# A change to a kernel

A Trainium2 kernel in raw Bass. Each change is traced through the code before it is run; then its result is given, and at the end why.

## The inputs

From the reference program:

~~~python
D_MODEL = 1024
BATCH = 1
SEQ = 256
DEPTH = 2
CHUNK = 64
D_POOL = D_MODEL // 4
POOL_WINDOWS = (2, 4, 8, 16)
N_POOL_GROUPS = len(POOL_WINDOWS)
POOL_GROUP = D_POOL // N_POOL_GROUPS
D_GMLP = 3 * D_MODEL // 8
GMLP_HEADS = 4
GMLP_HEAD_DIM = D_GMLP // GMLP_HEADS
GMLP_BLOCK = 128
D_CONV = D_MODEL - D_POOL - D_GMLP
CONV_WIDTH = 31
D_MIX = D_POOL + D_GMLP + D_CONV
D_IN = D_POOL + 2 * D_GMLP + 2 * D_CONV
D_FF = 2816
N_EXPERTS = 8
TOP_K = 2
D_FF_EXPERT = 3584
N_DENSE = (DEPTH + 1) // 2
N_MOE = DEPTH // 2
EPS = 1e-6
HEAD_DIM = 64
SWA_Q_HEADS = 8
SWA_KV_HEADS = 2
SWA_G = SWA_Q_HEADS // SWA_KV_HEADS
DSA_Q_HEADS = 8
DSA_KV_HEADS = 1
DSA_G = DSA_Q_HEADS // DSA_KV_HEADS
IDX_HEADS = 8
IDX_DIM = 32
TOPK_MAX = 256
WINDOW = 128
BLOCK = 128
ROPE_THETA = 10000.0
PLE_DIM = 256
MIX_WIDTH = (SWA_Q_HEADS + DSA_Q_HEADS) * HEAD_DIM
D_FF_2 = -(-(8 * D_MODEL) // (3 * 256)) * 256
DN_ALPHA = (2 * DEPTH) ** 0.25
DN_BETA = (8 * DEPTH) ** -0.25
LN_EPS = 1e-5
def setup_inputs(seed=0):
    out = dict(first_inputs(seed))
    for name, value in second_inputs(seed + 1).items():
        if name != "x":
            out[name + "_2"] = value
    return out
def setup_inputs(seed=0):
    import zlib
    import numpy as np
    out = dict(_drawn_inputs(seed))
    spreads = {}
    factors = {'attn_sinks_2': 8.0, 'idx_k_g_2': 8.0, 'idx_k_b_2': 8.0}
    for name, (base, spread) in spreads.items():
        noise = np.random.default_rng([zlib.crc32(name.encode()), seed]).standard_normal(out[name].shape)
        drawn = base * np.exp(spread * noise) if base else spread * noise
        out[name] = __import__('jax').numpy.asarray(drawn.astype(out[name].dtype))
    for name, factor in factors.items():
        out[name] = (out[name] * factor).astype(out[name].dtype)
    return out
~~~

## The kernel

This version passes the check below. Parts that the changes do not touch are left out, as marked.

~~~python
from contextlib import ExitStack
import numpy as np
import concourse.bass as bass
from concourse import mybir
P128 = 128
SEQ, D = 256, 1024
NB = SEQ // P128
KT = D // P128
DEPTH = 2
D_POOL, D_GM, D_CONV = 256, 384, 384
WINDOWS = (2, 4, 8, 16)
GROUP = D_POOL // len(WINDOWS)
GM_HEADS = 4
GM_HD = D_GM // GM_HEADS
CHUNK = 64
TAPS = 31
D_IN = D_POOL + 2 * D_GM + 2 * D_CONV
U0, V0 = D_POOL, D_POOL + D_GM
CV0, CG0 = V0 + D_GM, V0 + D_GM + D_CONV
D_FF, D_FF_E, EXPERTS = 2816, 3584, 8
EPS, LN_EPS = 1e-6, 1e-5
HD, Q_HEADS = 64, 8
IDX_HEADS, IDX_DIM = 8, 32
PLE = 256
TOPK = 64
ALPHA = (2 * DEPTH) ** 0.25
# ... lines 27 to 38 left out
R_N1, R_N2, R_DWB, R_LNG, R_LNB, R_PWB, R_PSC, R_DW = 0, 2, 4, 6, 8, 10, 12, 14
R_GMB = R_DW + DEPTH * TAPS
ROWS = R_GMB + DEPTH * GM_HEADS
def shape_constants():
    f32 = np.float32
    s = np.arange(SEQ)
    band = np.zeros((SEQ, len(WINDOWS), SEQ), f32)
    for g, w in enumerate(WINDOWS):
        inside = (s[:, None] <= s[None, :]) & (s[None, :] - s[:, None] < w)
        band[:, g] = inside / np.minimum(s + 1, w)[None, :].astype(f32) - np.eye(SEQ)
# ... lines 49 to 51 left out
    masks = np.stack([np.concatenate([older, causal], 1),
                      np.concatenate([np.zeros_like(causal), causal], 1)], 1).astype(f32)
    freq = np.concatenate([
        f32(10000.0) ** (-np.arange(h, dtype=f32) / f32(h)) for h in (HD // 2, IDX_DIM // 2)]).astype(f32)
    e = np.arange(EXPERTS)
    lower = (e[None, :] < e[:, None]).astype(f32).reshape(1, -1)
    moe = np.stack([i[:, None] < i[None, :], np.ones((P128, P128)), np.broadcast_to(i[None, :], (P128, P128))], 1).astype(f32)
    return {"c_ident": np.eye(P128, dtype=f32), "c_band": band, "c_masks": masks,
            "c_freq": freq.reshape(1, -1), "c_lower": lower, "c_moe": moe}
def build_program(nc, T):
# ... lines 62 to 66 left out
    with ctx:
        def sb(name, shape, dt=f32):
            return ctx.enter_context(nc.sbuf_tensor(name, shape, dt))
        def sem(name):
            return ctx.enter_context(nc.semaphore(name))
        def sb_rounded(name, shape):
            start = -(-nc.sbuf_base // 32) * 32
            wide = sb(name, shape)
            return wide, nc.alloc_sbuf_tensor_at(name + "_rounded", shape, f32r, offset=start)
        ident = sb("ident", [128, 128])
        band = sb("band", [128, NB, 4, SEQ])
        masks = sb("masks", [128, 2, 256])
        freq = sb("freq", [128, 48])
        lower = sb("lower", [128, EXPERTS, EXPERTS])
        parc = sb("parc", [128, KT, ROWS])
        router = sb("router", [128, KT, EXPERTS])
        poolw = sb("poolw", [128, DEPTH, 2, 128])
        wst = sb("wst", [128, DEPTH, GM_HEADS, 128])
        gmg = sb("gmg", [128, DEPTH, D_GM])
        sink = sb("sink", [128, DEPTH, Q_HEADS])
        ikg = sb("ikg", [128, DEPTH, IDX_DIM])
        ikb = sb("ikb", [128, DEPTH, IDX_DIM])
        pin = sb("pin", [128, NB, PLE])
        lnp = sb("lnp", [128, DEPTH, 4, D])
        lni = sb("lni", [128, 3, D])
        X = sb("X", [128, NB, D])
# ... lines 93 to 106 left out
        posi = sb("posi", [128, NB], mybir.dt.int32)
        SCR, SCRr = sb_rounded("SCR", [128, 16600])
        ps = ctx.enter_context(nc.psum_tensor("ps", [128, 8, 512], f32))
# ... lines 110 to 134 left out
        at = [0]
        def scr(n):
            at[0] += n
            assert at[0] <= 16600
            return SCR[:, at[0] - n:at[0]]
        def scr_r(n):
            at[0] += n
            return SCRr[:, at[0] - n:at[0]]
        Pm = scr(2 * D_IN).rearrange("p (b n) -> p b n", b=2)
        GH = scr(2 * D_CONV).rearrange("p (b n) -> p b n", b=2)
        CT = scr(3 * (SEQ + TAPS - 1)).rearrange("p (t n) -> p t n", t=3)
        ACC = scr(3 * SEQ).rearrange("p (t n) -> p t n", t=3)
        CN = scr(2 * D_CONV).rearrange("p (b n) -> p b n", b=2)
        HC = scr(3 * SEQ).rearrange("p (t n) -> p t n", t=3)
        GV = scr(2 * D_GM).rearrange("p (b n) -> p b n", b=2)
        YB = scr(2 * D_GM).rearrange("p (b n) -> p b n", b=2)
        YT = scr(2 * SEQ).rearrange("p (t n) -> p t n", t=2)
        MT = scr(KT * SEQ).rearrange("p (t n) -> p t n", t=KT)
        at[0] = 0
        par = scr(D)
        wsr = scr(DEPTH * GM_HEADS * 128).rearrange("p (l h n) -> p l h n", l=DEPTH, h=GM_HEADS)
        at[0] = 15360
        ang = scr(2 * 48).rearrange("p (b n) -> p b n", b=2)
        turn = scr(2 * 2 * 48).rearrange("p (c b n) -> p c b n", c=2, b=2)
        arg = scr(2 * 2 * 48).rearrange("p (c b n) -> p c b n", c=2, b=2)
        trig = scr(2 * 2 * 48).rearrange("p (c b n) -> p c b n", c=2, b=2)
        at[0] = 0
        UH, UL = [None, None], [None, None]
        for h in range(2):
            UH[h], UL[h] = scr_r(2048), scr_r(2048)
        DH, DL = scr_r(2048), scr_r(2048)
        XGH, XGL = (scr_r(KT * P128).rearrange("p (k n) -> p k n", k=KT) for _ in range(2))
        aTl = scr_r(2 * 2 * SEQ).rearrange("p (c f n) -> p c f n", c=2, f=2)
        xh = XNr[:, :, :].rearrange("p b n -> p (b n)").rearrange("p (k n) -> p k n", k=KT)
        xl = hTr[:, :, :]
        at[0] = 0
        OA, OD = scr(4096), scr(2048)
# ... lines 172 to 176 left out
        bandf = band[:, :, :, :].rearrange("p b w t -> p (b w t)")
# ... lines 178 to 182 left out
        at[0] = 0
        P2 = scr(2 * IN2).rearrange("p (b n) -> p b n", b=2)
        region = at[0]
# ... lines 186 to 189 left out
        at[0] = region
# ... lines 191 to 193 left out
        pt_om = at[0]
        PT = scr(2048).rearrange("p (k h q) -> p k h q", k=2, h=8)
        OM = scr(2048).rearrange("p (b n) -> p b n", b=2)
        at[0] = pt_om
# ... lines 198 to 201 left out
        at[0] = pt_om + 4096
# ... lines 203 to 207 left out
        at[0] = 12288
        SGP, PLEO = scr(2048), scr(2048)
        RL = XN[:, :, :].rearrange("p b n -> p (b n)")
        ident_loaded, x_loaded, par_loaded, mixer_loaded, attn_loaded, ln_loaded, pin_loaded = (
            sem(n) for n in ("ident_loaded", "x_loaded", "par_loaded", "mixer_loaded", "attn_loaded", "ln_loaded",
                             "pin_loaded"))
        zeroed = sem("zeroed")
# ... lines 215 to 218 left out
        par_psum, parc_ready, wst_psum, wst_ready = sem("par_psum"), sem("parc_ready"), sem("wst_psum"), sem("wst_ready")
        args_ready, trig_ready, rope_tables = sem("args_ready"), sem("trig_ready"), sem("rope_tables")
        std_ready, xn_ready, hT_psum, hT_ready = sem("std_ready"), sem("xn_ready"), sem("hT_psum"), sem("hT_ready")
        proj_psum, proj_evac = sem("proj_psum"), sem("proj_evac")
# ... lines 223 to 253 left out
        class Chain:
# ... lines 255 to 264 left out
            def enter(self, turn, per):
                self.outer.append((self.base, self.n))
                self.base, self.n = (self.base + self.n) + turn * per, 0
            def leave(self, per, turns):
                assert self.n == per, (self.n, per)
                self.base, self.n = self.outer.pop()
                self.n += per * turns
# ... lines 272 to 284 left out
        def _(sp):
            def cut(w, e, r0, rows, c0, n):
                return w[bass.ds(e, 1), bass.ds(r0, rows), bass.ds(c0, n)].rearrange("o (k p) n -> p (o k) n", p=128)
            def columns(slot, w, e, c0, n):
                dst = ringA[:, slot, 0:KT * n].rearrange("p (k n) -> p k n", k=KT)
                sp.dma_start(dst, cut(w, e, 0, D, c0, n)).then_inc(A_loaded[slot], 32)
            def gate_up(slot, wg, wu, e, cg, cu):
                dst = ringA[:, slot, :].rearrange("p (k u n) -> p k u n", k=KT, u=2)
                sp.dma_start(dst[:, :, 0, :], cut(wg, e, 0, D, cg, FN)).then_inc(A_loaded[slot], 16)
                sp.dma_start(dst[:, :, 1, :], cut(wu, e, 0, D, cu, FN)).then_inc(A_loaded[slot], 16)
            def rows(slot, w, e, r0):
                dst = ringD[:, slot, :].rearrange("p (k n) -> p k n", k=2)
                sp.dma_start(dst, cut(w, e, r0, FN, 0, D)).then_inc(D_loaded[slot], 16)
            def step_weights(wg, wu, wd, e, up0, s0, y, j):
                sp.wait_ge(u_ready[1], s0 + y - 1)
                gate_up(j, wg, wu, e, y * FN, y * FN + up0)
                down_rows(wd, e, s0, y - 2, (j + 1) % 2)
            def down_rows(wd, e, s0, y, slot):
                wait(sp, d_ready, s0 + y - 1)
                rows(slot, wd, e, y * FN)
            def feed_forward(wg, wu, wd, e, up0, s0, n):
                gate_up(1, wg, wu, e, FN, up0 + FN)
                step_weights(wg, wu, wd, e, up0, s0, 2, 0)
                step_weights(wg, wu, wd, e, up0, s0, 3, 1)
                with sp.Fori(2, n // 2) as i:
                    for j in range(2):
                        step_weights(wg, wu, wd, e, up0, s0, 2 * i + j, j)
                if n % 2:
# ... lines 313 to 319 stand in the diff
                        sp.wait_ge(proj_psum, 4 * l + c - 1)
                    elif l:
                        sp.wait_ge(u_ready[1], STEPS)
                    columns(c % 2, T["w_in"], l, D_IN - C1 * (c + 1), C1)
                if l:
                    sp.wait_ge(d_ready, STEPS)
                sp.dma_start(ringD[:, 0, 0:3 * D_CONV].rearrange("p (k n) -> p k n", k=3),
                             cut(T["conv_pw_w"], l, 0, D_CONV, 0, D_CONV)).then_inc(D_loaded[0], 16)
                for n in range(2):
                    sp.wait_ge(proj_psum, 4 * l + n + 3)
                    columns(n, T["w_out"], l, 512 * n, 512)
                if l == 0:
                    sp.wait_ge(mix_psum, 1)
                    gate_up(0, T["ffn_wg"], T["ffn_wu"], 0, 0, 0)
                    sp.wait_ge(mix_psum, 2)
                    feed_forward(T["ffn_wg"], T["ffn_wu"], T["ffn_wd"], 0, 0, 0, STEPS)
            EG, EU, ED = T["moe_wg"], T["moe_wu"], T["moe_wd"]
            sp.wait_ge(mix_psum, 3)
            gate_up(0, EG, EU, 0, 0, 0)
            sp.wait_ge(mix_psum, 4)
            gate_up(1, EG, EU, 0, FN, FN)
            def further_steps(e, s0):
                with sp.Fori(0, STEPS_E // 2 - 1) as i:
# ... lines 343 to 345 left out
            with sp.Fori(1, EXPERTS) as e:
                s0 = MOE_STEP0 + STEPS_E * e
                for j in range(2):
                    sp.wait_ge(u_ready[1], s0 + j - 1)
# ... lines 350 to 354 left out
            def second_block(r, e):
                with sp.Fori(0, STEPS_E) as i:
                    sp.wait_ge(ov_free, STEPS_E * r + i + 1)
                    dst = OA.rearrange("p (k u n) -> p k u n", k=KT, u=2)
                    sp.dma_start(dst[:, :, 0, :], cut(EG, e, 0, D, i * FN, FN)).then_inc(ov_loaded, 16)
                    sp.dma_start(dst[:, :, 1, :], cut(EU, e, 0, D, i * FN, FN)).then_inc(ov_loaded, 16)
                    sp.dma_start(OD.rearrange("p (k n) -> p k n", k=2), cut(ED, e, i * FN, FN, 0, D)).then_inc(ov_loaded, 16)
            overflowing(sp, second_block)
            with sp.Fori(0, DEPTH) as l:
                q = l + 2
                s0 = B2_STEP0 + STEPS * l
                sp.wait_ge(u_ready[1], s0)
                for c in range(4):
                    if c >= 2:
                        sp.wait_ge(proj_psum, 4 * q + c - 1)
                    columns(c % 2, T["w_in_2"], l, C2 * c, C2)
                sp.wait_ge(d_ready, s0)
                rows(0, T["w_pp_2"], l, 0)
                sp.dma_start(pin[:, :, :], T["p_2"][bass.ds(l, 1), 0, :, :].rearrange("o (b p) n -> p (o b) n", p=128)
                             ).then_inc(pin_loaded, 16)
                for n in range(2):
                    sp.wait_ge(proj_psum, 4 * q + n + 3)
                    columns(n, T["w_o_2"], l, 512 * n, 512)
                for n in range(2):
                    sp.wait_ge(mix_psum, 2 * q + n + 1)
                    columns(n, T["w_pg_2"], l, 512 * n, 512)
                sp.wait_ge(pg_psum, 2 * l + 1)
                gate_up(0, T["w_gu_2"], T["w_gu_2"], l, 0, D_FF)
                sp.wait_ge(pp_psum, l + 1)
                feed_forward(T["w_gu_2"], T["w_gu_2"], T["w_down_2"], l, D_FF, s0, STEPS)
            sp.wait_ge(xln_ready, 1 + 2 * DEPTH)
            sp.dma_start(T["out"].rearrange("o (b p) d -> p (o b) d", p=128), X[:, :, :]).then_inc(stored, 16)
            sp.wait_ge(stored, 16)
        @block.tensor
        def _(pe):
            mm = nc.tensor.matmul
            def tr(out, in_, n=128):
                return nc.tensor.transpose(out, in_, ident[0:n, 0:n])
            def slotA(slot, n):
                return ringA[:, slot, 0:KT * n].rearrange("p (k n) -> p k n", k=KT)
            def to_features(t, src):
                for k in range(KT):
                    for b in range(NB):
                        c = (k % 2) * SEQ + b * 128
                        m = tr(ps[:, k // 2, c:c + 128], src[:, b, k * 128:(k + 1) * 128])
# ... lines 400 to 437 left out
            def turn_act(s, par_, blocks=NB):
                pe.wait_ge(act_ready, s + 1)
                for f in range(2):
                    for b in range(blocks):
                        c = f * SEQ + b * 128
                        m = tr(ps[:, 2 * par_, c:c + 128], am[:, par_, b, f * 128:(f + 1) * 128])
                m.then_inc(aT_psum, 1)
            def down(s, par_, first=False, last=False, blocks=NB):
                pe.wait_ge(aT_ready, s + 1)
                pe.wait_ge(d_ready, s + 1)
                for f in range(2):
                    for n in range(2):
                        for b in range(blocks):
                            lhs = [part[:, par_, f, b * 128:(b + 1) * 128] for part in (aT, aTl)]
                            m = parts(ps[:, 4 + 2 * b + n, :], slice(1024 * f + 512 * n, 1024 * f + 512 * n + 512), lhs,
                                      (DH, DL), first and f == 0, last and f == 1)
                m.then_inc(down_done, 1)
            pe.wait_ge(ident_loaded, 16)
            pe.wait_ge(par_loaded, 16 * 9)
# ... lines 457 to 469 stand in the diff
                up(s0, 0, False)
                up(s0 + 1, 1, False)
                turn_act(s0, 0)
                up(s0 + 2, 0)
                turn_act(s0 + 1, 1)
                down(s0, 0, first=True)
                with pe.Fori(0, (n - 3) // 2) as i:
                    s = s0 + 2 * i + 3
                    up(s, 1)
                    turn_act(s - 1, 0)
                    down(s - 2, 1)
                    up(s + 1, 0)
                    turn_act(s, 1)
                    down(s - 1, 0)
                s = s0 + n
                turn_act(s - 1, 0)
                down(s - 2, 1)
                down(s - 1, 0, last=True)
            a_base = [(0, 0), (9, 8)]
            for l in range(DEPTH):
                pe.wait_ge(xn_ready, 2 * (2 * l + 1))
                to_features(2 * l, XN)
# ... lines 492 to 497 stand in the diff
                        c = (t % 2) * SEQ + b * 128
                        m = tr(ps[:, t // 2, c:c + 128], GH[:, b, t * 128:(t + 1) * 128])
# ... lines 500 to 505 stand in the diff
                               band[:, b, 2 * g:2 * g + 2, :], start=(b == 0), stop=(b == NB - 1))
                m.then_inc(pool1_psum, 1)
                pe.wait_ge(gv_ready, l + 1)
                for b in range(NB):
                    for h in range(GM_HEADS):
                        m = mm(ps[:, 4 + b, h * GM_HD:(h + 1) * GM_HD], wst[:, l, h, :],
                               GV[:, b, h * GM_HD:(h + 1) * GM_HD], start=True, stop=True)
                m.then_inc(z_psum, 1)
                pe.wait_ge(yt_ready, 4 * (l + 1))
                for g in range(2):
                    m = mm(ps[:, 2, g * SEQ:(g + 1) * SEQ], poolw[:, l, g, :], YT[:, g, :], start=True, stop=True)
                m.then_inc(pool2_psum, 1)
                pe.wait_ge(yb_ready, l + 1)
                for t in range(3):
                    for b in range(NB):
                        c = (t % 2) * SEQ + b * 128
                        m = tr(ps[:, 6 + t // 2, c:c + 128], YB[:, b, t * 128:(t + 1) * 128])
# ... lines 523 to 527 left out
                for b in range(NB):
                    for t in range(3):
                        m = tr(ps[:, b, t * 128:(t + 1) * 128], ACC[:, t, b * 128:(b + 1) * 128])
                m.then_inc(cl_psum, 1)
                pe.wait_ge(cn_ready, l + 1)
                for t in range(3):
                    for b in range(NB):
                        c = (t % 2) * SEQ + b * 128
                        m = tr(ps[:, 2 + t // 2, c:c + 128], CN[:, b, t * 128:(t + 1) * 128])
# ... lines 537 to 539 left out
                pw = ringD[:, 0, 0:3 * D_CONV].rearrange("p (k n) -> p k n", k=3)
# ... lines 541 to 552 left out
            pe.wait_ge(attn_loaded, 16 * 8)
            for b in range(NB):
                for k in range(KT):
                    m = mm(ps[:, 4, b * EXPERTS:(b + 1) * EXPERTS], hT[:, k, b * 128:(b + 1) * 128], router[:, k, :],
# ... lines 557 to 575 left out
            def turn_gates(src, done):
                for b in range(NB):
                    m = tr(ps[:, 1, b * 128:(b + 1) * 128], src[:, b, :])
# ... lines 579 to 635 left out
            def second_block(r, e):
# ... lines 637 to 641 left out
                with pe.Fori(0, STEPS_E) as i:
# ... lines 643 to 649 left out
                    for f in range(2):
                        m = tr(ps[:, 2, f * 128:(f + 1) * 128], am[:, 0, 0, f * 128:(f + 1) * 128])
# ... lines 652 to 661 left out
            with pe.Fori(0, DEPTH) as l:
# ... lines 663 to 665 left out
                to_features(2 * l + 4, X)
# ... lines 667 to 672 left out
                for t in range(14):
                    for b in range(NB):
                        c = (t % 2) * SEQ + b * 128
                        m = tr(ps[:, t // 2, c:c + 128], flat[t][:, b].rearrange("p u d -> p (u d)"))
# ... lines 677 to 680 left out
                for b in range(NB):
# ... lines 682 to 703 left out
                    for kind, S, expd, vcol in ((0, Sswa, swa_exp, lambda h: VA + HD * (h // 4)),
# ... lines 705 to 707 left out
                        for g in range(2 * (b + 1)):
# ... lines 709 to 711 left out
                            for h in range(h0, h0 + 4):
                                m = tr(ps[:, 4 + g % 2, (h - h0) * 128:(h - h0 + 1) * 128],
# ... lines 714 to 723 left out
                for t in range(KT):
                    for b in range(NB):
                        c = (t % 2) * SEQ + b * 128
                        m = tr(ps[:, t // 2, c:c + 128], OM[:, b, t * 128:(t + 1) * 128])
# ... lines 728 to 734 left out
                for k in range(2):
                    for b in range(NB):
                        c = k * SEQ + b * 128
                        m = tr(ps[:, 0, c:c + 128], pin[:, b, k * 128:(k + 1) * 128])
# ... lines 739 to 741 left out
                to_features(2 * l + 5, X)
# ... lines 743 to 755 left out
        def _(pool):
            TTn = nc.gpsimd.tensor_tensor
            nc.gpsimd.memset(par, 0.0).then_inc(zeroed, 1)
            nc.gpsimd.memset(poolw[:, :, :, :], 0.0).then_inc(zeroed, 1)
            nc.gpsimd.memset(CT[:, :, 0:TAPS - 1], 0.0).then_inc(zeroed, 1)
            nc.gpsimd.memset(wst[:, :, :, 0:64], 0.0).then_inc(zeroed, 1)
            nc.gpsimd.memset(eps1, EPS).then_inc(zeroed, 1)
            nc.gpsimd.memset(eps2, LN_EPS).then_inc(zeroed, 1)
            pool.wait_ge(mixer_loaded, 16 * 5)
            for l in range(DEPTH):
                if l:
                    pool.wait_ge(x_ready, 2 * l)
                    nc.gpsimd.memset(CT[:, :, 0:TAPS - 1], 0.0).then_inc(zeroed, 1)
                pool.wait_ge(gn_ready, 2 * (l + 1))
                TTn(GV, GV, gmg[:, l, :].unsqueeze(1).broadcast_to([128, NB, D_GM]), ALU.mult).then_inc(gv_ready, 1)
# ... lines 771 to 776 left out
            with pool.Fori(0, DEPTH) as l:
# ... lines 778 to 780 left out
                def over(table, n, d):
                    return table[:, :, :].unsqueeze(2).broadcast_to([128, NB, n, d])
                TTn(RQI, heads(QI, 8, 32), over(cosI, 8, 32), ALU.mult).then_inc(cos_part, 1)
                TTn(RQ[:, :, 0:8, :], heads(QA, 8, HD), over(cosA, 8, HD), ALU.mult).then_inc(cos_part, 1)
                TTn(RQ[:, :, 8:16, :], heads(QB, 8, HD), over(cosA, 8, HD), ALU.mult).then_inc(cos_part, 1)
                for k, c0 in ((0, KA), (1, KA + HD), (2, KB)):
                    TTn(RK[:, :, k, :, :], P2[:, :, c0:c0 + HD].unsqueeze(2).broadcast_to([128, NB, 2, HD]),
                        over(cosA, 2, HD), ALU.mult).then_inc(cos_part, 1)
        @block.scalar
        def _(act):
            fn = nc.scalar.activation
            chain = Chain(act, act_chain)
            def load(dst, src, s):
                act.dma_start(dst, src).then_inc(s, 16)
# ... lines 795 to 821 stand in the diff
                chain.wait()
                fn(std, ss, ACT.Sqrt, scale=1.0 / D, bias=eps1).then_inc(std_ready, 1)
            def features(t, gain):
                for k in range(4):
                    act.wait_ge(hT_psum, 4 * t + k // 2 + 1)
                    src = ps[:, k // 2, (k % 2) * SEQ:(k % 2 + 1) * SEQ]
                    fn(hT[:, k, :], src, ACT.Copy, scale=1.0 if gain is None else gain(k)).then_inc(hT_ready, 1)
            def silu(s, par_, blocks):
                act.wait_ge(gu_psum, s + 1)
                wait(act, act_ready, s - 1)
                fn(sil[:, par_, 0:blocks, :], ps[:, 2 * par_:2 * par_ + blocks, 0:FN], ACT.Silu).then_inc(silu_ready, 1)
            def split_up(s, par_, use, h):
                if h == 0:
                    act.wait_ge(A_loaded[par_], 32 * use)
                wait(act, (u0_used, gu_psum)[h], s)
                fn(UH[h], ringA[:, par_, 2048 * h:2048 * h + 2048], ACT.Copy).then_inc(u_hi[h], 1)
            def split_down(s, par_, use):
# ... lines 839 to 841 left out
                fn(DH, ringD[:, slot, :], ACT.Copy).then_inc(d_hi, 1)
            def split_act(s, par_, blocks=NB):
                act.wait_ge(aT_psum, s + 1)
                wait(act, down_done, s - 1)
                fn(aT[:, par_, :, 0:128 * blocks],
                   ps[:, 2 * par_, :].rearrange("p (f n) -> p f n", f=2)[:, :, 0:128 * blocks], ACT.Copy).then_inc(aT_hi, 1)
# ... lines 848 to 859 left out
            def split_stream(t, turn):
                for h in range(2):
                    act.wait_ge(hT_ready, 8 * t + 8)
                    fn(xh[:, 4 * h:4 * h + 4, :], hT[:, 4 * h:4 * h + 4, :], ACT.Copy).then_inc(xs_hi, 1)
# ... lines 864 to 876 left out
            def tokens_out(e):
                act.wait_ge(xg_psum, e + 1)
                for h in range(2):
                    fn(XGH[:, 4 * h:4 * h + 4, :].rearrange("p k n -> p (k n)"), ps[:, 6 + h, :],
                       ACT.Copy).then_inc(xg_hi, 1)
            def output_out(s):
                act.wait_ge(down_done, s)
                fn(YE.rearrange("p (n c) -> p n c", n=2), ps[:, 4:6, :], ACT.Copy).then_inc(ye_ready, 1)
            def expert(e, s, first=False, last=False):
# ... lines 886 to 888 left out
                    step(s + 2 * i + 1, 1, a0 + i + 2, d1 + i + 1, 1)
                step(s, 0, a1 + 1, None if first else d0, 1)
                step(s + 1, 1, a0 + 2, d1 + 1, 1)
                if not first:
                    output_out(s)
                pair(1)
                act.wait_ge(gt_psum, e + 1)
                fn(GT, ps[:, 1, 0:SEQ], ACT.Copy).then_inc(gt_ready, 1)
                with act.Fori(2, STEPS_E // 2 - 1) as i:
                    pair(i)
                i = STEPS_E // 2 - 1
                step(s + 2 * i, 0, a1 + i + 1, d0 + i, 1)
                step(s + 2 * i + 1, 1, None if last else a0 + i + 2, d1 + i + 1, 1, None if last else lambda: tokens_out(e + 1))
# ... lines 902 to 918 stand in the diff
                    act.wait_ge(x_ready, 2)
                    rms(2)
                features(2 * l, lambda k: parc[:, k, R_N1 + l:R_N1 + l + 1])
                def cols(c):
# ... lines 923 to 928 stand in the diff
                evac_proj(l, 2, cols(2))
                act.wait_ge(proj_evac, 4 * l + 3)
                for b in range(NB):
                    chain.then(fn(GV[:, b, :], Pm[:, b, V0:V0 + D_GM], ACT.Square, accum_out=gm_ss[:, b:b + 1]))
                chain.wait()
                fn(gm_std, gm_ss, ACT.Sqrt, scale=1.0 / D_GM, bias=eps1).then_inc(gm_std_ready, 1)
                act.wait_ge(gluT_psum, l + 1)
                fn(CT[:, 0:2, TAPS - 1:], ps[:, 0, :].rearrange("p (t n) -> p t n", t=2), ACT.Copy).then_inc(ct_ready, 1)
                fn(CT[:, 2, TAPS - 1:], ps[:, 1, 0:SEQ], ACT.Copy).then_inc(ct_ready, 1)
                act.wait_ge(gm_rstd_ready, l + 1)
                for b in range(NB):
                    fn(GV[:, b, :], Pm[:, b, V0:V0 + D_GM], ACT.Copy, scale=gm_rstd[:, b:b + 1]).then_inc(gn_ready, 1)
                evac_proj(l, 3, cols(3))
                act.wait_ge(pool1_psum, l + 1)
                for g in range(2):
                    for h in range(2):
# ... lines 945 to 950 stand in the diff
                        load(lnp[:, :, k, :], rep(T[n]), ln_loaded)
                else:
                    load(bandf[:, 0:3 * P128].rearrange("p (k n) -> p k n", k=3), T["c_moe"], moe_loaded)
                    load(gain2, rep(T["norm2_g"][l]), moe_loaded)
                act.wait_ge(z_psum, l + 1)
                for b in range(NB):
                    for h in range(GM_HEADS):
                        c = slice(h * GM_HD, (h + 1) * GM_HD)
                        r = R_GMB + l * GM_HEADS + h
                        fn(YB[:, b, c], ps[:, 4 + b, c], ACT.Identity, bias=parc[:, 0, r:r + 1]).then_inc(zb_ready, 1)
                act.wait_ge(pool2_psum, l + 1)
                for g in range(2):
                    fn(MT[:, g, :], ps[:, 2, g * SEQ:(g + 1) * SEQ], ACT.Copy,
                       scale=parc[:, g, R_PSC + l:R_PSC + l + 1]).then_inc(mt_ready, 1)
                act.wait_ge(ybT_psum, l + 1)
                fn(MT[:, 2:4, :], ps[:, 6, :].rearrange("p (t n) -> p t n", t=2), ACT.Copy).then_inc(mt_ready, 1)
                fn(MT[:, 4, :], ps[:, 7, 0:SEQ], ACT.Copy).then_inc(mt_ready, 1)
# ... lines 968 to 970 left out
                for t in range(3):
                    fn(HC[:, t, :], ps[:, 2 + t // 2, (t % 2) * SEQ:(t % 2 + 1) * SEQ], ACT.Silu,
                       scale=parc[:, t, R_LNG + l:R_LNG + l + 1], bias=parc[:, t, R_LNB + l:R_LNB + l + 1]).then_inc(hc_ready, 1)
                act.wait_ge(pw_psum, l + 1)
                for d in range(3):
                    fn(MT[:, 5 + d, :], ps[:, d // 2, (d % 2) * SEQ:(d % 2 + 1) * SEQ], ACT.Identity,
                       bias=parc[:, d, R_PWB + l:R_PWB + l + 1]).then_inc(mt_ready, 1)
# ... lines 978 to 982 left out
                features(2 * l + 1, lambda k: parc[:, k, R_N2 + l:R_N2 + l + 1])
# ... lines 984 to 999 left out
            def second_block(r, e):
                act.wait_ge(ov_xg_psum, 2 * r + 2)
                fn(OX.rearrange("p (c k) n -> p c (k n)", c=2), ps[:, 6:8, :], ACT.Copy).then_inc(ov_xg, 1)
                fn(GT, ps[:, 1, 0:SEQ], ACT.Copy).then_inc(ov_xg, 1)
                with act.Fori(0, STEPS_E) as i:
# ... lines 1005 to 1008 left out
                    fn(OT, ps[:, 2, 0:256].rearrange("p (f n) -> p f n", f=2), ACT.Copy).then_inc(ov_aT, 1)
# ... lines 1010 to 1016 left out
            with act.Fori(0, DEPTH) as l:
# ... lines 1018 to 1022 left out
                for i in range(0, 7, 2):
                    act.wait_ge(qkT_psum, 7 * l + i + 1)
                    fn(TT[:, 2 * i:2 * i + 2, :].rearrange("p t n -> p (t n)"), ps[:, i, :], ACT.Copy).then_inc(qkT_act, 1)
                for b in range(NB):
# ... lines 1027 to 1029 left out
                    for kind, S, scored, nm, den, done in ((0, Sswa, swa_scored, swa_nm, swa_den, swa_exp),
# ... lines 1031 to 1038 left out
                        for g in range(2 * (b + 1)):
                            act.wait_ge(pt_psum, g0 + g + 1)
                            h0 = 4 * (g % 2)
                            fn(PT[:, g // 2, h0:h0 + 4, :].rearrange("p h q -> p (h q)"), ps[:, 4 + g % 2, :],
                               ACT.Copy).then_inc(pt_ready, 1)
                for i in range(2):
                    act.wait_ge(omT_psum, 4 * l + i + 1)
                    fn(MT2[:, 2 * i:2 * i + 2, :].rearrange("p t n -> p (t n)"), ps[:, i, :], ACT.Copy).then_inc(mt2_act, 1)
                act.wait_ge(pT_psum, l + 1)
                fn(PPT.rearrange("p k n -> p (k n)"), ps[:, 0, :], ACT.Copy).then_inc(pT_ready, 1)
# ... lines 1049 to 1059 left out
        def _(dve):
# ... lines 1061 to 1070 left out
            def rope_angles():
                dve.wait_ge(attn_loaded, 16 * 8)
                link(V.tensor_copy(posf, posi[:, :]))
                for b in range(NB):
                    then(V.tensor_scalar(ang[:, b, :], freq[:, :], posf[:, b:b + 1], None, ALU.mult))
                chain.wait()
                for c in range(2):
                    then(V.tensor_scalar(turn[:, c], ang, 1.0 / TURN, 0.25 * c, ALU.mult, ALU.add))
                chain.wait()
                link(V.tensor_scalar(turn, turn, MAGIC, MAGIC, ALU.add, ALU.subtract))
                for c in range(2):
                    then(V.scalar_tensor_tensor(arg[:, c], turn[:, c], -T1_, ang, ALU.mult, ALU.add))
                chain.wait()
                for part in (T2_, T3_):
                    link(V.scalar_tensor_tensor(arg, turn, -part, arg, ALU.mult, ALU.add))
                link(V.tensor_scalar(arg[:, 1], arg[:, 1], np.pi / 2, None, ALU.add))
                V.tensor_scalar(arg, arg, PI, -PI, ALU.min, ALU.max).then_inc(args_ready, 1)
            def normed(t):
                dve.wait_ge(std_ready, t + 1)
                link(V.reciprocal(rstd, std))
                for b in range(NB):
                    V.tensor_scalar(XN[:, b, :], X[:, b, :], rstd[:, b:b + 1], None, ALU.mult).then_inc(xn_ready, 1)
            def features(t, gain):
                for k in range(4, KT):
                    dve.wait_ge(hT_psum, 4 * t + k // 2 + 1)
                    src = ps[:, k // 2, (k % 2) * SEQ:(k % 2 + 1) * SEQ]
                    if gain is None:
                        ins = V.tensor_copy(hT[:, k, :], src)
                    else:
                        ins = V.tensor_scalar(hT[:, k, :], src, gain(k), None, ALU.mult)
# ... lines 1101 to 1142 left out
                    step(s0 + 2 * i + 1, 1)
                step(s0 + STEPS - 1, 0, ahead=False)
                split_act(s0 + STEPS - 1, 0)
                split_down(s0 + STEPS - 1, 0)
            def add_down(done, gate=None):
                for b in range(NB):
                    src = psf[:, 2048 + 1024 * b:3072 + 1024 * b]
                    if gate is None:
                        ins = V.tensor_tensor(X[:, b, :], X[:, b, :], src, ALU.add)
                    else:
                        ins = V.scalar_tensor_tensor(X[:, b, :], src, gate(b), X[:, b, :], ALU.mult, ALU.add)
                    done(b, ins)
            for l in range(DEPTH):
                normed(2 * l)
# ... lines 1157 to 1164 stand in the diff
                V.reciprocal(gm_rstd, gm_std).then_inc(gm_rstd_ready, 1)
                dve.wait_ge(ct_ready, 2 * (l + 1))
                dve.wait_ge(zeroed, 6 + l)
                for t in range(3):
                    then(V.tensor_scalar(ACC[:, t, :], CT[:, t, 0:SEQ], parc[:, t, R_DW + TAPS * l:R_DW + TAPS * l + 1],
                                         parc[:, t, R_DWB + l:R_DWB + l + 1], ALU.mult, ALU.add))
                with dve.Fori(0, TAPS - 2) as i:
                    chain.enter(i, 3)
                    for t in range(3):
                        chain.wait(back=2)
                        then(V.scalar_tensor_tensor(ACC[:, t, :], CT[:, t, bass.ds(i + 1, SEQ)],
                                                    parc[:, t, bass.ds(i + R_DW + TAPS * l + 1, 1)], ACC[:, t, :],
                                                    ALU.mult, ALU.add))
                chain.leave(3, TAPS - 2)
                for t in range(3):
                    chain.wait(back=2 - t)
                    V.scalar_tensor_tensor(ACC[:, t, :], CT[:, t, TAPS - 1:TAPS - 1 + SEQ],
                                           parc[:, t, R_DW + TAPS * l + TAPS - 1:R_DW + TAPS * l + TAPS], ACC[:, t, :],
                                           ALU.mult, ALU.add).then_inc(conv_ready, 1)
                dve.wait_ge(cl_psum, l + 1)
                for b in range(NB):
                    then(V.bn_stats(bst[:, b, 0, :], ps[:, b, 0:D_CONV]))
                chain.wait()
                for b in range(NB):
                    ins = V.bn_aggr(mv[:, b, :], bst[:, b, 0, :])
                ins.then_inc(cl_var, 1)
                dve.wait_ge(cl_std, l + 1)
                link(V.reciprocal(lrstd, lstd))
                for b in range(NB):
# ... lines 1194 to 1199 stand in the diff
                        x = X[:, b, 512 * n:512 * n + 512]
                        ins = V.tensor_tensor(x, x, ps[:, 4 + 2 * b + n, :], ALU.add)
                ins.then_inc(x_ready, 1)
                dve.wait_ge(x_ready, 2 * l + 1)
                normed(2 * l + 1)
                for h in range(2):
                    split_up((0, MOE_STEP0)[l], 0, h)
                features(2 * l + 1, lambda k: parc[:, k, R_N2 + l:R_N2 + l + 1])
                if l == 0:
                    split_stream(0)
                    feed_forward(0)
                    dve.wait_ge(down_done, STEPS)
                    add_down(lambda b, ins: ins.then_inc(x_ready, 1) if b else None)
# ... lines 1213 to 1221 left out
            then(V.tensor_reduce(gmax, logit, AX.X, ALU.max))
            for b in range(NB):
# ... lines 1224 to 1229 left out
                link(V.tensor_tensor(ties, ties, lower[:, :, :], ALU.mult))
                link(V.tensor_tensor(beats, beats, ties, ALU.add))
                link(V.tensor_reduce(rank[:, b, :], beats, AX.X, ALU.add))
# ... lines 1233 to 1237 left out
            link(V.tensor_reduce(gden, gexp, AX.X, ALU.add))
# ... lines 1239 to 1249 left out
            then(V.tensor_reduce(over_list[:, 0:1], over_flag, AX.X, ALU.add))
            link(V.tensor_tensor(over_pairs, lower[:, :, :], over_flag.unsqueeze(1).broadcast_to([128, EXPERTS, EXPERTS]), ALU.mult))
            link(V.tensor_reduce(over_rank, over_pairs, AX.X, ALU.add))
# ... lines 1253 to 1257 left out
            link(V.tensor_reduce(over_list[:, 1:], over_pick, AX.X, ALU.add))
# ... lines 1259 to 1264 left out
            def add_scattered():
                for b, n, bank in ((0, 0, 1), (0, 1, 3), (1, 0, 6), (1, 1, 7)):
                    x = X[:, b, n * 512:(n + 1) * 512]
# ... lines 1268 to 1331 left out
            def layer_norm(i, g, b_):
                for b in range(NB):
                    for c in range(2):
                        then(V.bn_stats(bst[:, b, c, :], X[:, b, 512 * c:512 * c + 512]))
# ... lines 1336 to 1342 left out
                for b in range(NB):
                    then(V.scalar_tensor_tensor(X[:, b, :], X[:, b, :], mv[:, b, 0:1], g, ALU.subtract, ALU.mult))
                chain.wait()
                for b in range(NB):
                    ins = V.scalar_tensor_tensor(X[:, b, :], X[:, b, :], lrstd[:, b:b + 1], b_, ALU.mult, ALU.add)
# ... lines 1348 to 1351 left out
            for b in range(NB):
                then(V.scalar_tensor_tensor(X[:, b, :], X[:, b, :], rstd[:, b:b + 1], lni[:, 0, :], ALU.mult, ALU.mult))
# ... lines 1354 to 1356 left out
            with dve.Fori(0, DEPTH) as l:
# ... lines 1358 to 1387 left out
                link(V.tensor_tensor(KN, KN, both(ikg[:, bass.ds(l, 1), :]), ALU.mult))
                link(V.tensor_tensor(KN, KN, both(ikb[:, bass.ds(l, 1), :]), ALU.add))
# ... lines 1390 to 1409 left out
                for b in range(NB):
                    nk = 128 * (b + 1)
                    causal = masks[:, 1, 256 - nk:256]
# ... lines 1413 to 1418 left out
                    link(V.scalar_tensor_tensor(S, per_head(psf[:, 2048:2048 + 8 * nk]), HD ** -0.5,
                                                bias(masks[:, 0, 256 - nk:256]), ALU.mult, ALU.add))
                    link(V.tensor_reduce(swa_m, S, AX.X, ALU.max))
                    snk = sink[:, bass.ds(l, 1), :].rearrange("p o (a t) -> p (o t) a", t=2)
# ... lines 1423 to 1446 left out
                    link(V.tensor_reduce(dsa_m, S, AX.X, ALU.max))
# ... lines 1448 to 1461 left out
                for n in range(2):
                    dve.wait_ge(mix_psum, 2 * l + n + 5)
                    for b in range(NB):
                        x = X[:, b, 512 * n:512 * n + 512]
# ... lines 1466 to 1476 left out
                xf = X[:, :, :].rearrange("p b n -> p (b n)")
# ... lines 1478 to 1488 left out
            chain.leave(PER_LAYER, DEPTH)
OUT_SHAPE = (1, SEQ, D)
def kernel(**inputs):
# ... lines 1492 to 1496 left out
    T = {n: nc.dram_tensor(f"in_{n}", a.shape, mybir.dt.from_np(a.dtype), kind="ExternalInput").ap()
         for n, a in arrays.items()}
    T["out"] = nc.dram_tensor("out", OUT_SHAPE, mybir.dt.float32, kind="ExternalOutput").ap()
    build_program(nc, {n: t[0] if n.startswith("moe_") and n != "moe_router" else t for n, t in T.items()})
    run = run_bass_kernel_spmd(nc, [{f"in_{n}": a for n, a in arrays.items()}], core_ids=[0])
    return run.results[0]["out"]
~~~

## The check

Each version is built for the chip and then run in the instruction-level simulator with its race detector on. The run must end, and the outputs must be finite and agree with the reference within bounds. A version can fail by a data race, a semaphore race, a deadlock, NaN or inf, wrong values, a read of memory that it has not written, or a refusal by the build. The simulator fills memory that was never written with NaN and refuses most reads of bytes that still belong to an earlier tile.

## Change 1, to the kernel above

~~~diff
--- before.py
+++ after.py
@@ -313,7 +313,15 @@
                     step_weights(wg, wu, wd, e, up0, s0, n - 1, 0)
                 down_rows(wd, e, s0, n - 2, (n - 1) % 2)
                 down_rows(wd, e, s0, n - 1, n % 2)
-            sp.dma_start(X[:, :, :], T["x"].rearrange("o (b p) d -> p (o b) d", p=128)).then_inc(x_loaded, 16)
+            def load(dst, src, s):
+                sp.dma_start(dst, src).then_inc(s, 16)
+            load(X[:, :, :], T["x"].rearrange("o (b p) d -> p (o b) d", p=128), x_loaded)
+            sp.wait_ge(zeroed, 6)
+            for r, n in ((R_N1, "norm1_g"), (R_N2, "norm2_g"), (R_DWB, "conv_dw_b"), (R_LNG, "conv_ln_g"),
+                         (R_LNB, "conv_ln_b"), (R_PWB, "conv_pw_b"), (R_PSC, "pool_scale")):
+                load(par[r:r + DEPTH, 0:T[n].shape[1]], T[n], par_loaded)
+            load(par[R_DW:R_DW + DEPTH * TAPS, 0:D_CONV], T["conv_dw_w"].rearrange("l t c -> (l t) c"), par_loaded)
+            load(par[R_GMB:ROWS, 0:128], T["gm_b"].rearrange("l h i -> (l h) i"), par_loaded)
             for l in range(DEPTH):
                 for c in range(4):
                     if c >= 2:
@@ -457,13 +465,7 @@
             for k in range(KT):
                 m = tr(ps[:, k // 4, (k % 4) * 128:(k % 4) * 128 + ROWS], par[0:ROWS, k * 128:(k + 1) * 128], ROWS)
             m.then_inc(par_psum, 1)
-            pe.wait_ge(mixer_loaded, 16 * 5)
-            for l in range(DEPTH):
-                for h in range(GM_HEADS):
-                    m = tr(ps[:, 2 + l, h * 128:(h + 1) * 128], wsr[:, l, h, :])
-            m.then_inc(wst_psum, 1)
             pe.wait_ge(parc_ready, 2)
-            pe.wait_ge(wst_ready, 2)
             def pipeline(s0, turn):
                 n = STEPS
                 pe.wait_ge(xs_ready, 2 * turn + 2)
@@ -492,6 +494,12 @@
                 a0, a1 = a_base[l]
                 for c in range(3):
                     project(l, c, C1, (a0, a1)[c % 2] + c // 2 + 1)
+                    if l + c == 0:
+                        pe.wait_ge(mixer_loaded, 16 * 5)
+                        for d in range(DEPTH):
+                            for h in range(GM_HEADS):
+                                m = tr(ps[:, 2 + d, h * 128:(h + 1) * 128], wsr[:, d, h, :])
+                        m.then_inc(wst_psum, 1)
                 pe.wait_ge(glu_ready, l + 1)
                 for t in range(3):
                     for b in range(NB):
@@ -500,6 +508,7 @@
                 m.then_inc(gluT_psum, 1)
                 project(l, 3, C1, a1 + 2)
                 pe.wait_ge(proj_evac, 4 * l + 4)
+                pe.wait_ge(wst_ready, 2)
                 for g in range(2):
                     for b in range(NB):
                         m = mm(ps[:, 2 + g, :], Pm[:, b, g * 128:(g + 1) * 128],
@@ -795,27 +804,6 @@
             def rep(ap):
                 return ap.partition_broadcast(128)
             load(ident[:, :], T["c_ident"], ident_loaded)
-            act.wait_ge(zeroed, 6)
-            for r, n in ((R_N1, "norm1_g"), (R_N2, "norm2_g"), (R_DWB, "conv_dw_b"), (R_LNG, "conv_ln_g"),
-                         (R_LNB, "conv_ln_b"), (R_PWB, "conv_pw_b"), (R_PSC, "pool_scale")):
-                load(par[r:r + DEPTH, 0:T[n].shape[1]], T[n], par_loaded)
-            load(par[R_DW:R_DW + DEPTH * TAPS, 0:D_CONV], T["conv_dw_w"].rearrange("l t c -> (l t) c"), par_loaded)
-            load(par[R_GMB:ROWS, 0:128], T["gm_b"].rearrange("l h i -> (l h) i"), par_loaded)
-            load(wsr, T["gm_ws"].rearrange("l h i j -> i l h j"), mixer_loaded)
-            for g in range(2):
-                load(poolw[64 * g:64 * g + 64, :, :, 64 * g:64 * g + 64],
-                     T["pool_w"].rearrange("l (r g) c d -> g c l r d", g=2)[g], mixer_loaded)
-            load(gmg[:, :, :], rep(T["gm_norm_g"]), mixer_loaded)
-            load(band[:, :, :, :], T["c_band"].rearrange("(b p) w t -> p b w t", p=128), mixer_loaded)
-            load(masks[:, :, :], T["c_masks"], attn_loaded)
-            load(freq[:, :], rep(T["c_freq"][0]), attn_loaded)
-            load(lower[:, :, :].rearrange("p a b -> p (a b)"), rep(T["c_lower"][0]), attn_loaded)
-            with nc.allow_non_contiguous_dma(reason="256 positions, one per partition"):
-                load(posi[:, :], T["positions_2"].rearrange("o (b p) -> p (o b)", p=128), attn_loaded)
-            load(sink[:, :, :], rep(T["attn_sinks_2"]), attn_loaded)
-            load(ikg[:, :, :], rep(T["idx_k_g_2"]), attn_loaded)
-            load(ikb[:, :, :], rep(T["idx_k_b_2"]), attn_loaded)
-            load(router[:, :, :], T["moe_router"][0].rearrange("(k p) e -> p k e", p=128), attn_loaded)
             def rms(t):
                 for b in range(NB):
                     chain.then(fn(XN[:, b, :], X[:, b, :], ACT.Square, accum_out=ss[:, b:b + 1]))
@@ -902,17 +890,19 @@
             def evac_proj(q, c, dst):
                 act.wait_ge(proj_psum, 4 * q + c + 1)
                 fn(dst, ps[:, 4 + 2 * (c % 2):6 + 2 * (c % 2), 0:dst.shape[2]], ACT.Copy).then_inc(proj_evac, 1)
+            act.wait_ge(zeroed, 6)
             act.wait_ge(x_loaded, 16)
             rms(0)
+            load(wsr, T["gm_ws"].rearrange("l h i j -> i l h j"), mixer_loaded)
+            for g in range(2):
+                load(poolw[64 * g:64 * g + 64, :, :, 64 * g:64 * g + 64],
+                     T["pool_w"].rearrange("l (r g) c d -> g c l r d", g=2)[g], mixer_loaded)
+            load(gmg[:, :, :], rep(T["gm_norm_g"]), mixer_loaded)
+            load(band[:, :, :, :], T["c_band"].rearrange("(b p) w t -> p b w t", p=128), mixer_loaded)
             act.wait_ge(par_psum, 1)
             for g in range(2):
                 fn(parc[:, 4 * g:4 * g + 4, :], ps[:, g, :].rearrange("p (k n) -> p k n", k=4)[:, :, 0:ROWS],
                    ACT.Copy).then_inc(parc_ready, 1)
-            act.wait_ge(wst_psum, 1)
-            raw = ps[:, 2:4, :].rearrange("p l (h i) -> p (l h) i", h=GM_HEADS)
-            wsf = wst[:, :, :, :].rearrange("p l h i -> p (l h) i")
-            fn(wsf[0:64, :, :], raw[0:64, :, :], ACT.Copy).then_inc(wst_ready, 1)
-            fn(wsf[64:128, :, 64:128], raw[64:128, :, 64:128], ACT.Copy).then_inc(wst_ready, 1)
             act.wait_ge(parc_ready, 2)
             for l in range(DEPTH):
                 if l:
@@ -923,6 +913,12 @@
                     c0 = D_IN - C1 * (c + 1)
                     return Pm[:, :, c0:c0 + C1]
                 evac_proj(l, 0, cols(0))
+                if l == 0:
+                    act.wait_ge(wst_psum, 1)
+                    raw = ps[:, 2:4, :].rearrange("p l (h i) -> p (l h) i", h=GM_HEADS)
+                    wsf = wst[:, :, :, :].rearrange("p l h i -> p (l h) i")
+                    fn(wsf[0:64, :, :], raw[0:64, :, :], ACT.Copy).then_inc(wst_ready, 1)
+                    fn(wsf[64:128, :, 64:128], raw[64:128, :, 64:128], ACT.Copy).then_inc(wst_ready, 1)
                 evac_proj(l, 1, cols(1))
                 act.wait_ge(proj_evac, 4 * l + 2)
                 fn(GH, Pm[:, :, CG0:CG0 + D_CONV], ACT.Sigmoid).then_inc(sg_ready, 1)
@@ -945,6 +941,15 @@
                         r = slice(64 * h, 64 * h + 64)
                         fn(YT[r, g, :], ps[r, 2 + g, h * SEQ:(h + 1) * SEQ], ACT.Copy).then_inc(yt_ready, 1)
                 if l == 0:
+                    load(masks[:, :, :], T["c_masks"], attn_loaded)
+                    load(freq[:, :], rep(T["c_freq"][0]), attn_loaded)
+                    load(lower[:, :, :].rearrange("p a b -> p (a b)"), rep(T["c_lower"][0]), attn_loaded)
+                    with nc.allow_non_contiguous_dma(reason="256 positions, one per partition"):
+                        load(posi[:, :], T["positions_2"].rearrange("o (b p) -> p (o b)", p=128), attn_loaded)
+                    load(sink[:, :, :], rep(T["attn_sinks_2"]), attn_loaded)
+                    load(ikg[:, :, :], rep(T["idx_k_g_2"]), attn_loaded)
+                    load(ikb[:, :, :], rep(T["idx_k_b_2"]), attn_loaded)
+                    load(router[:, :, :], T["moe_router"][0].rearrange("(k p) e -> p k e", p=128), attn_loaded)
                     for k, n in enumerate(("final_g", "ln_in_g_2", "ln_in_b_2")):
                         load(lni[:, k, :], rep(T[n]), ln_loaded)
                     for k, n in enumerate(("ln1_g_2", "ln1_b_2", "ln2_g_2", "ln2_b_2")):
@@ -1157,8 +1162,6 @@
                 if l == 0:
                     dve.wait_ge(parc_ready, 2)
                 features(2 * l, lambda k: parc[:, k, R_N1 + l:R_N1 + l + 1])
-                if l == 0:
-                    rope_angles()
                 dve.wait_ge(sg_ready, l + 1)
                 V.tensor_tensor(GH, GH, Pm[:, :, CV0:CV0 + D_CONV], ALU.mult).then_inc(glu_ready, 1)
                 dve.wait_ge(gm_std_ready, l + 1)
@@ -1194,6 +1197,8 @@
                     ins = V.tensor_scalar(CN[:, b, :], ps[:, b, 0:D_CONV], mv[:, b, 0:1], lrstd[:, b:b + 1],
                                           ALU.subtract, ALU.mult)
                 ins.then_inc(cn_ready, 1)
+                if l == 0:
+                    rope_angles()
                 for n in range(2):
                     dve.wait_ge(mix_psum, 2 * l + n + 1)
                     for b in range(NB):
~~~

### Trace

1. The diff by hunk.
 - SP: `x` now goes through a local `load`. `wait_ge(zeroed, 6)` and nine loads into `par` (`par_loaded`) come before the weight loop.
 - PE, before the loop: the eight `wsr` transposes into banks 2 and 3, with `wst_psum`, and `wait_ge(wst_ready, 2)` are removed.
 - PE, layer loop: after `project(0, 0, ...)`, the `mixer_loaded` wait, the transposes and the `wst_psum` increment are added. `wait_ge(wst_ready, 2)` now stands before the pool matmuls.
 - ACT, start: 22 loads are removed (`par`, mixer and attn groups).
 - ACT, before the layers: `wait_ge(zeroed, 6)`, then `rms(0)`, then the five mixer loads. The `wst` evacuation is removed.
 - ACT, layer 0: the `wst_psum` wait and the `wst` copies come after `evac_proj(l, 0, cols(0))`. The eight attn loads come after the `yt_ready` copies.
 - DVE: `rope_angles()` moves from after `features(0)` to after `cn_ready` of layer 0.

2. SP loads. `par` is zeroed by Pool, and all six initial memsets precede `zeroed` = 6, so the loads follow the zeroing. Seven plus one plus one is nine loads, which makes 144, and PE waits `16 * 9`. Pool's zeroing waits for nothing, so SP is not held for ever. The `x` load is issued first, and its count is still 16. Closed.

3. Counts of the moved loads. Mixer: `wsr`, two `poolw`, `gmg`, `band` is five, which makes 80; PE and Pool wait `16 * 5`. Attn: `masks`, `freq`, `lower`, `posi`, `sink`, `ikg`, `ikb`, `router` is eight, which makes 128; DVE and PE wait `16 * 8`. ACT issues the attn loads before `z_psum`, and DVE asks for them only after `cn_ready`. The counts close.

4. Does `rope_angles()` in its later place overwrite live scratch? Its tables start at float 15360: `ang` takes 96, then `turn`, `arg` and `trig` take 192 each, ending at 16032. The mixer views are `Pm` 0..3584, `GH` to 4352, `CT` to 5210, `ACC` to 5978, `CN` to 6746, `HC` to 7514, `GV` to 8282, `YB` to 9050, `YT` to 9562 and `MT` to 11610. The split buffers run 5 pairs deep: `UH`/`UL` to 8192, `DH`/`DL` to 12288, `XGH`/`XGL` to 14336 and `aTl` to 15360. None reaches 15360. ACT's wait on `args_ready` is on a left-out line, so its position against `cn_ready` cannot be settled here.

5. PSUM for the moved transposes. `to_features(0, XN)` fills banks 0 to 3. The transposes then write banks 2 and 3, which the feature copies read. `project(0, 0, ...)` comes between and consumes all of `hT`; its waits are left out. Its output goes to banks 4 and 5 according to `4 + 2 * (c % 2)`. The later GLU transposes use banks 0 and 1, and the pool matmuls use banks 2 and 3 after `wst_ready` 2, so the `wst` readers are finished there. The last use closes by that added wait.

6. What SBUF do the moved transposes read? The second carving starts with `at[0] = 0`, then `par = scr(D)` is floats 0..1024, and `wsr = scr(DEPTH * GM_HEADS * 128)` is floats 1024..2048. `Pm` is carved from the same zero, 2 blocks of 1792: block 0 is 0..1792 and block 1 is 1792..3584. So `wsr` shares bytes with `Pm`. The old code had ACT wait `wst_psum` 1 before the layer loop, hence before any write of `Pm`.

7. Does the first write to `Pm` now wait for the transposes? The chunk width follows from four chunks covering `D_IN` = 1792, so C1 = 448. `cols(0)` has `c0 = D_IN - C1` = 1344, so `Pm[:, :, 1344:1792]` is SCR 1344..1792 and 3136..3584. The first range lies wholly inside `wsr`. With `wsr` index l*512 + h*128, offsets 320..768 belong to layer 0 heads 2 (second half) and 3, and layer 1 heads 0 and 1.

8. ACT order in layer 0: `features(0, ...)`, then `evac_proj(0, 0, cols(0))`, which does `act.wait_ge(proj_psum, 1)` and writes those floats, and only then `act.wait_ge(wst_psum, 1)`. PE order: `project(0, 0, ...)` raises `proj_psum` to 1, then waits `mixer_loaded` 80, then issues transposes reading `wsr`, and then raises `wst_psum`. Once `proj_psum` is 1, ACT's write and PE's reads are both free to run. The earlier ACT waits (`par_psum`, `parc_ready`, `hT_psum`) all concern PE work before those reads. The Trainium skill's architecture page says engines run in parallel and synchronize only through semaphores. No semaphore here orders read before write.

9. Is there a second pair on the same bytes? The `wsr` DMA writes 1024..2048, and ACT issued it without later waiting `mixer_loaded` before `evac_proj`. The DMA page states that data has landed only at the full completion count. PE's wait on 80 is after `proj_psum` 1, so it does not cover ACT's write. The DMA write and the ACT copy are therefore also unordered.

10. Another chunk: `evac_proj(0, 1, cols(1))` writes 896..1344 and 2688..3136, but stands after ACT's `wst_psum` wait, so it is ordered against `wsr`. Its overlap with `par` (896..1024) is behind `par_psum`. Only chunk 0 is open.

11. Weighing: the unordered ACT write into `wsr` floats 1344..1792, against PE's transposes and against the load itself, exists on every schedule in layer 0. If the write lands first, the spatial weights would also be finite but wrong, which ranks behind the race itself. The hidden position of the `args_ready` wait is only an open point. The forecast is that the race detector reports a data race on the SBUF scratch.

Verdict before the run: it fails with a data race (chance of passing: 4 in 100).

### Result

The version failed with a data race.

~~~text
RaceCondition: Single-core race (core 0)
WRITE(SCR) without proper synchronization with prior op READ(SCR) which is PE instruction #43, but this WRITE is only synchronized with PE instructions through #40.
Prior Instruction I-724 :  PE Matmult out=[dt.float32@ps_set+1280:[[4096, 128], [1, 128]]] in=[dt.float32@ident_set:[[128, 128], [1, 128]], dt.float32@SCR_set+1280:[[16600, 128], [1, 128]]] start_tensor_calc=True stop_tensor_calc=True is_transpose=True tile_size=(128, 128) tile_position=(0, 0) 
Current Instruction I-3645 : ACT Activation wait:S[proj_psum]>=1 out=[dt.float32@SCR_set+1344:[[16600, 128], [1792, 2], [1, 448]]] in=[dt.float32@ps_set+2048:[[4096, 128], [512, 2], [1, 448]], 0, 1, 0] func=ActivationFunctionType.Copy  update:S[proj_evac]++1
~~~

## Trying a fix

Step 8 found it: PE's read at `SCR_set+1280` is `wsr` layer 0, head 2, and ACT's write from `SCR_set+1344` is `cols(0)`, held only by `proj_psum` >= 1. Putting `evac_proj(l, 0, cols(0))` behind the `wst_psum` wait also orders step 9's load.

~~~diff
--- before.py
+++ after.py
@@ -913,5 +913,4 @@
                     c0 = D_IN - C1 * (c + 1)
                     return Pm[:, :, c0:c0 + C1]
-                evac_proj(l, 0, cols(0))
                 if l == 0:
                     act.wait_ge(wst_psum, 1)
@@ -920,4 +919,5 @@
                     fn(wsf[0:64, :, :], raw[0:64, :, :], ACT.Copy).then_inc(wst_ready, 1)
                     fn(wsf[64:128, :, 64:128], raw[64:128, :, 64:128], ACT.Copy).then_inc(wst_ready, 1)
+                evac_proj(l, 0, cols(0))
                 evac_proj(l, 1, cols(1))
                 act.wait_ge(proj_evac, 4 * l + 2)
~~~

`wst_psum` rises after all eight transposes, which themselves wait for `mixer_loaded` 80, so both the load and the reads precede the first write to `Pm`. PE raises `wst_psum` before `project(0, 1, ...)`, needing no evacuation of chunk 0 by then, so no cycle is seen; no count changes. The remaining risk is ACT's hidden `args_ready` wait: if it stands ahead of work that DVE needs before `rope_angles()`, a deadlock would appear. Passing is much more probable. Chance of passing: 88 in 100.

The patched version passed the check.

The run confirms that ordering chunk 0's evacuation behind `wst_psum` closes the race on `SCR`, and that no deadlock follows; the patched version was not run on a chip. The patch cures the fault and keeps the change. It gives up the overlap of that evacuation with the `wsr` transposes. The `wst` copies, which ACT also runs, need not come first: moving `act.wait_ge(wst_psum, 1)` alone ahead of the evacuation would order the same accesses to `SCR` (not run). The forecast's `args_ready` risk rested on left-out lines.

## Why change 1 failed

The deciding rule, that engines are ordered only by semaphores, is in the Trainium skill's architecture page. Before the change ACT waited for `wst_psum` ahead of the layer loop, which protected the storage that `wsr` shares with `Pm`. A chip could therefore be harmed too: transposes could read projection values as weights (not run).

The trace in hindsight. The forecast was right, by the real cause. Steps 6 to 8 decided it.

Step 4 is false in "run 5 pairs deep": there are four pairs, `UH`/`UL` twice, `DH`/`DL` and `XGH`/`XGL`, plus `aTl`. Its end, 15360, is right. Step 8 lists `parc_ready` among the waits that "all concern PE work", but ACT's own copies raise it; it orders nothing on PE beyond `par_psum`, so the conclusion stands.

Step 9's second race, the `wsr` load against the same copy, follows from the printed waits, but the message does not name it. The patched version orders that load too, because the transposes wait for `mixer_loaded` before `wst_psum` rises. Step 4's `args_ready` doubt and step 5's `project` waits rested on left-out lines; the patched version keeps both orders, and its pass settles for the simulator that neither fails.

To carry over. When a semaphore wait is moved later on one engine past a write to storage that two views may share, compute both views' ranges and check that the write is still ordered after the other engine's reads and after the DMA load of those bytes.
